# A change to a kernel

A Trainium2 kernel in raw Bass. Each change is traced through the code before it is run; then its result is given, and at the end why.

## The inputs

From the reference program:

~~~python
D_MODEL = 1024
BATCH = 1
SEQ = 128
DEPTH = 1
DEC_BATCH = 1
DEC_SEQ = 512
PAST_LEN = 128
GRID_W = 64
D_RNN = 1024
RNN_HEADS = 16
RNN_HB = D_RNN // RNN_HEADS
CONV_W = 4
RG_C = 8.0
D_POOL = 512
POOL_WINDOWS = (2, 4, 8, 16)
POOL_GROUPS = 4
POOL_GW = D_POOL // POOL_GROUPS
D_IN = 2 * D_RNN + D_POOL + 2 * D_MODEL
PEER_HEADS = 8
PEER_DKEY = 256
PEER_DHALF = PEER_DKEY // 2
N_KEYS = 128
N_EXPERTS = N_KEYS * N_KEYS
PEER_TOPK = 16
PEER_BLOCK = 128
EPS = 1e-6
POS_BASE = 10000.0
kernel_name = 'hybrid_rglru_pool_peer_flow_step'
_drawn_inputs = setup_inputs
def setup_inputs(seed: int = 0) -> dict:
    key = jax.random.key(seed)
    ks = jax.random.split(key, 32)
    f32 = jnp.float32
    def nrm(k, shape, scale):
        return jax.random.normal(k, shape, f32) * scale
    a8 = jax.random.uniform(ks[14], (DEPTH, 2, D_RNN), f32, 0.9, 0.999)
    sig = a8 ** (1.0 / RG_C)
    rg_lambda = jnp.log(sig) - jnp.log1p(-sig)
    return {
        'x_prompt': nrm(ks[0], (BATCH, SEQ, D_MODEL), 1.0),
        'x_sample': nrm(ks[1], (DEC_BATCH, DEC_SEQ, D_MODEL), 1.0),
        'state_rglru': nrm(ks[2], (DEC_BATCH, DEPTH, 2, D_RNN), 0.5),
        'c': nrm(ks[3], (DEC_BATCH, D_MODEL), 1.0),
        'c_ctx': nrm(ks[4], (D_MODEL,), 1.0),
        'norm1_g': 1.0 + nrm(ks[5], (DEPTH, D_MODEL), 0.02),
        'norm2_g': 1.0 + nrm(ks[6], (DEPTH, D_MODEL), 0.02),
        'w_mod': nrm(ks[7], (DEPTH, D_MODEL, 6 * D_MODEL), D_MODEL ** -0.5),
        'b_mod': nrm(ks[8], (DEPTH, 6 * D_MODEL), 0.01),
        'w_in': nrm(ks[9], (DEPTH, D_MODEL, D_IN), D_MODEL ** -0.5),
        'conv_w': nrm(ks[10], (DEPTH, CONV_W, D_RNN), CONV_W ** -0.5),
        'conv_b': nrm(ks[11], (DEPTH, D_RNN), 0.01),
        'rg_wa': nrm(ks[12], (DEPTH, 2, RNN_HEADS, RNN_HB, RNN_HB), RNN_HB ** -0.5),
        'rg_ba': nrm(ks[13], (DEPTH, 2, D_RNN), 0.01),
        'rg_wx': nrm(ks[15], (DEPTH, 2, RNN_HEADS, RNN_HB, RNN_HB), RNN_HB ** -0.5),
        'rg_bx': nrm(ks[16], (DEPTH, 2, D_RNN), 0.01),
        'rg_lambda': rg_lambda,
        'w_up_rnn': nrm(ks[17], (DEPTH, D_RNN, D_MODEL), D_RNN ** -0.5),
        'pool_w': nrm(ks[18], (DEPTH, POOL_GROUPS, POOL_GW, POOL_GW), POOL_GW ** -0.5),
        'pool_b': nrm(ks[19], (DEPTH, D_POOL), 0.01),
        'pool_scale': 1.0 + nrm(ks[20], (DEPTH, D_POOL), 0.02),
        'w_up_pool': nrm(ks[21], (DEPTH, D_POOL, D_MODEL), D_POOL ** -0.5),
        'w_o': nrm(ks[22], (DEPTH, D_MODEL, D_MODEL), D_MODEL ** -0.5),
        'peer_wq': nrm(ks[23], (DEPTH, D_MODEL, PEER_HEADS * PEER_DKEY), D_MODEL ** -0.5),
        'peer_keys': nrm(ks[24], (DEPTH, PEER_HEADS, 2, N_KEYS, PEER_DHALF), PEER_DHALF ** -0.5),
        'peer_u': nrm(ks[25], (DEPTH, N_EXPERTS, D_MODEL), D_MODEL ** -0.5),
        'peer_v': nrm(ks[26], (DEPTH, N_EXPERTS, D_MODEL), 1.0),
        'final_g': 1.0 + nrm(ks[27], (D_MODEL,), 0.02),
    }
def setup_inputs(seed=0):
    import zlib
    import numpy as np
    out = dict(_drawn_inputs(seed))
    spreads = {}
    factors = {'rg_ba': 32.162,
     'rg_bx': 16.334,
     'pool_b': 4.361,
     'pool_scale': 3.482,
     'final_g': 29.426,
     'conv_b': 2.73}
    for name, (base, spread) in spreads.items():
        noise = np.random.default_rng([zlib.crc32(name.encode()), seed]).standard_normal(out[name].shape)
        drawn = base * np.exp(spread * noise) if base else spread * noise
        out[name] = __import__('jax').numpy.asarray(drawn.astype(out[name].dtype))
    for name, factor in factors.items():
        out[name] = (out[name] * factor).astype(out[name].dtype)
    return out
~~~

## The kernel

This version passes the check below. Parts that the changes do not touch are left out, as marked.

~~~python
import concourse.bass as bass
from concourse import mybir
D = 1024
KC = D // 128
TA, TB = 128, 512
T = TA + TB
HALF = T // 2
NT = T // 128
HEADS, TOPK, NKEY = 8, 16, 128
SLOTS = HEADS * TOPK
EPS = 1e-6
RAW, SPL, SBANKS = 4, 2, 2
GAP = 3
W = TA + GAP + TB + 1
WH = W // 2
PADX = 16
PW = PADX + TA + PADX + TB + PADX
BIG = -3.0e38
# ... lines 19 to 26 stand in the diff
S_H1, S_PB, S_A, S_MG, S_H2, S_END = 0, 8, 12, 20, 28, 36
def hold(eng, sem, value, settled):
    eng.wait_ge(sem, value)
    eng.sem_inc(settled, 1)
class Chain:
    def __init__(self, eng, sem, settled):
        self.eng, self.sem, self.settled, self.total, self.base, self.n, self.looping = eng, sem, settled, 0, 0, 0, False
    def enter(self, i, per):
        if not self.looping:
            self.total, self.looping = self.total + self.n, True
        self.base, self.n, self.per = i * per + self.total, 0, per
    def leave(self, times):
        assert self.n == self.per, (self.n, self.per)
        self.total += times * self.per
# ... lines 41 to 52 left out
def build(nc, xT, posT, cT, vecs_d, iota_d, invc_d, gw_d, pw_d, keys_d, wblk, ublk, u_tab, v_tab, ident_d, iota128_d, gel_d, gate_d, yT, st_out):
    f32, f32r, u32 = mybir.dt.float32, mybir.dt.float32r, mybir.dt.uint32
    ALU, ACT, AX = mybir.AluOpType, mybir.ActivationFunctionType, mybir.AxisListType
    ds = bass.ds
    keep = []
    def sb(name, shape, dt=f32):
        g = nc.sbuf_tensor(name, shape, dt)
        t = g.__enter__()
        keep.append(g)
        return t
    def free_to(mark):
        while len(keep) > mark:
            keep.pop().__exit__(None, None, None)
# ... lines 66 to 68 left out
    raw = sb("raw", [128, RAW, D])
    wHi = sb("wHi", [128, SPL, D], f32r)
# ... lines 71 to 74 left out
    ones = sb("ones", [128, 128])
    iota16 = sb("iota16", [128, 16])
    cvec = sb("cvec", [128, KC * 2])
# ... lines 78 to 87 left out
    wf = sb("wf", [128, 2, TB])
    wfHi = sb("wfHi", [128, 2, TB], f32r)
    wfLo = sb("wfLo", [128, 2, TB], f32r)
    free_to(halves_mark)
    hHi = sb("hHi", [128, KC, T], f32r)
    hLo = sb("hLo", [128, KC, T], f32r)
# ... lines 94 to 97 left out
    sq = sb("sq", [128, 2, T])
# ... lines 99 to 113 left out
    free_to(rec_mark)
# ... lines 115 to 121 left out
    free_to(mix_mark)
    aHi = sb("aHi", [128, KC, T], f32r)
    aLo = sb("aLo", [128, KC, T], f32r)
    gy = sb("gy", [128, 2, T])
    sga = gy
    sgb = sb("sgb", [128, 2, T])
# ... lines 128 to 134 stand in the diff
    sw = sb("sw", [128, 2, NKEY])
    s16 = sb("s16", [128, TOPK])
    c16 = sb("c16", [128, TOPK], u32)
    i1f = sb("i1f", [128, 2, NT * TOPK])
    ab = sb("ab", [128, 2, NT * TOPK], u32)
    abf = sb("abf", [128, 2, NT * TOPK])
    esel = abf
    CI = sb("CI", [128, NT * TOPK], u32)
# ... lines 143 to 162 stand in the diff
             "lo_ready prod_done split_free xpp_ready pooled_ready poolmm_done py_ready sp_e sp_ready "
# ... lines 164 to 170 stand in the diff
    s = {n: sem(n) for n in names}
    raw_ld = [sem(f"raw_ld{j}") for j in range(RAW)]
    raw_used = [sem(f"raw_used{j}") for j in range(RAW)]
    psum_free = [sem(f"psum_free{j}") for j in range(4)]
# ... lines 175 to 178 left out
    def vcol(j, n=1):
        return vecs[:, ds(j, n)]
    NSMALL = 10
    @block.sync
    def _(sp_):
        sp_.dma_start(x[:, :, :], xT).then_inc(s["x_ld"], 16)
        for dst, src in ((hs[:, :, 0:TB], posT), (cvec[:, :], cT), (vecs[:, :], vecs_d), (iota16[:, :], iota_d),
# ... lines 186 to 189 left out
        for j in range(RAW):
            sp_.dma_start(raw[:, j, :], wblk[j, :, :]).then_inc(raw_ld[j], 16)
        with sp_.Fori(1, NB // RAW) as i:
            for j in range(RAW):
                sp_.wait_ge(raw_used[j], i)
                sp_.dma_start(raw[:, j, :], wblk[ds(i * RAW + j, 1), :, :].rearrange("a p n -> (a p) n")
                              ).then_inc(raw_ld[j], 16)
        with sp_.Fori(0, NE // RAW) as i:
            for j in range(RAW):
                sp_.wait_ge(raw_used[j], i + B_U // RAW)
                sp_.dma_start(raw[:, j, :], ublk[ds(i * RAW + j, 1), :, :].rearrange("a p n -> (a p) n")
                              ).then_inc(raw_ld[j], 16)
        def value_group(i):
            for j in range(RAW):
                sp_.wait_ge(raw_used[j], i + B_V // RAW)
                sp_.dma_start(raw[:, j, :], v_tab[ds(i * (RAW * 128) + j * 128, 128), :]).then_inc(raw_ld[j], 16)
            if isinstance(i, int):
                for h in range(2):
                    sp_.wait_ge(gel_st[h], 16 * NE // 2)
                    sp_.wait_ge(gate_st[h], 16 * (NT - 1))
            for j in range(4):
                if not isinstance(i, int):
                    sp_.wait_ge(s["wf_ready"], i * 4 + (j - 3))
                for which, src in enumerate((gate_d, gel_d)):
                    sp_.dma_start(gsr[:, j, which, :], src[ds(i * 4 + j, 1), :, :].rearrange("a p n -> (a p) n")
                                  ).then_inc(gs_ld[j], 16)
        value_group(0)
        with sp_.Fori(1, NE // RAW) as i:
            value_group(i)
        sp_.wait_ge(s["st_ready"], 1)
        sp_.dma_start(st_out, stfin[:, :, :]).then_inc(s["st_st"], 16)
        sp_.wait_ge(s["y_ready"], KC)
        sp_.dma_start(yT, hs[:, :, :]).then_inc(s["y_st"], 16)
        sp_.wait_ge(s["st_st"], 16)
# ... lines 224 to 248 stand in the diff
            hold(pool, s["eg_ready"], i + (1 if base == 0 else SLOTS // 8 + 1), s["pool_held"])
        def gather(i, base, n, j, tab):
            hold(pool, s["row_free"], i * n + (base + j + 1), s["pool_held"])
            pool.indirect_dma_start(out=rows[:, j % UR, :], out_offset=None, in_=tab,
                                    in_offset=bass.IndirectOffsetOnAxis(ap=Eg[:, j:j + 1], axis=0)
                                    ).then_inc(row_ld[j % UR], 16)
        pool.wait_ge(s["e_ready"], 1)
# ... lines 256 to 274 stand in the diff
                pe.wait_ge(psum_free[pslot], prior)
            for k in range(kk):
                st = (k == 0)
                for a, (w_, xs) in enumerate(((wHi, (hi, lo)), (wLo, (hi,)))):
                    for b, x_ in enumerate(xs):
                        for h in range(2):
                            last = nc.tensor.matmul(P[pslot][:, h, 0:HALF], w_[:, sl, k * 128:(k + 1) * 128],
# ... lines 282 to 307 stand in the diff
                product(0, B_XP + m, P_XP + m, m % 2, m // 2 if m > 1 else None, hHi, hLo).then_inc(s["prod_done"], 1)
            if m > 0:
                pe.wait_ge(s["pooled_ready"], m)
                if m > 1:
                    pe.wait_ge(s["py_ready"], m - 1)
                for h in range(2):
                    last = nc.tensor.matmul(P[2][:, h, 0:HALF], poolw[:, m - 1, :],
                                            pooled[:, h * HALF:(h + 1) * HALF], start=True, stop=True)
                last.then_inc(s["poolmm_done"], 1)
        def gates(m, d):
# ... lines 318 to 321 left out
            for kind in range(2):
                for h in range(2):
                    last = nc.tensor.matmul(P[2 + kind][:, h, 0:WH], gw[:, (d * 2 + kind) * 8 + m, :],
                                            xc[:, m % 2, h * WH:(h + 1) * WH], start=True, stop=True)
            last.then_inc(s["gates_done"], 1)
        for m in range(KC + 1):
            if m > 0:
                gates(m - 1, 0)
            pr = P_XR + m
            product(0, B_XR + m, pr, pr % 2, pr // 2, hHi, hLo).then_inc(s["prod_done"], 1)
            if m > 0:
                gates(m - 1, 1)
        for m in range(1, KC):
            pr = P_YR + m
            product(0, B_YR + m, pr, pr % 2, pr // 2, hHi, hLo).then_inc(s["prod_done"], 1)
        pe.wait_ge(s["sig_done"], 2 * KC)
        def mix(m):
# ... lines 339 to 358 stand in the diff
            for t in range(NT):
                last = nc.tensor.matmul(P[pr][:, t // 4, (t % 4) * 128:(t % 4 + 1) * 128],
                                        qf[j % 2][:, t * 128:(t + 1) * 128],
                                        keysT[:, ds(i * 4 + j, 1), :].rearrange("p a n -> p (a n)"),
                                        start=True, stop=True)
# ... lines 364 to 370 stand in the diff
            for j in range(4):
                if i * 4 + j < 15:
                    qprod(i, j + 1)
                scores(i, j)
        pe.wait_ge(s["S_ready"], 16)
        for k in range(KC):
            last = nc.tensor.transpose(P[2][:, k // 4, (k % 4) * 128:(k % 4 + 1) * 128], hs[:, k, 0:TA], ident[:, :])
        last.then_inc(s["tr_done"], 1)
        pe.wait_ge(psum_free[0], 30)
        def expert_scores(i, n0, j):
            pe.wait_ge(raw_used[j], i + ((B_U + n0) // 4 + 1))
            pe.wait_ge(s["gel_free"], i * 4 + (n0 + j + 1))
            for k in range(KC):
                for a, (w_, xs) in enumerate(((wHi, (hHi, hLo)), (wLo, (hHi,)))):
                    for b, x_ in enumerate(xs):
                        last = nc.tensor.matmul(P[0][:, j % 2, :], w_[:, j % 2, k * 128:(k + 1) * 128],
                                                x_[:, k, TA:T], start=(k == 0 and a == 0 and b == 0),
                                                stop=(k == KC - 1 and a == 1))
            last.then_inc(s["prod_done"], 1)
# ... lines 390 to 392 left out
        pe.wait_ge(s["sm_ready"], 1)
# ... lines 394 to 397 left out
        last.then_inc(s["tr2_done"], 1)
        with pe.Fori(0, NE // 8) as i:
            for j in range(4):
                expert_scores(i, NE // 2, j)
                for q in range(2):
                    pe.wait_ge(s["oh_ready"], i * 8 + (j * 2 + q + 1))
                    pe.wait_ge(s["bank_free"], i * 8 + (j * 2 + q + 1))
# ... lines 405 to 407 left out
                    last.then_inc(s["gmm_done"], 1)
        def values(i, j, first=False, final=False):
            pe.wait_ge(raw_used[j], i + (B_V // 4 + 1))
            pe.wait_ge(s["wlo_ready"], i * 4 + (j + 1))
# ... lines 412 to 417 left out
            last.then_inc(s["prod_done"], 1)
# ... lines 419 to 423 left out
        for j in range(4):
            values(NE // 4 - 1, j, final=(j == 3))
        pe.wait_ge(s["acc_ready"], 1)
        pe.wait_ge(s["x3_ready"], 1)
        for k in range(KC):
            last = nc.tensor.transpose(P[0][:, k // 4, (k % 4) * 128:(k % 4 + 1) * 128],
                                       acc[:, k * 128:(k + 1) * 128], ident[:, :])
        last.then_inc(s["accT_done"], 1)
        norm_sum(2)
    @block.scalar
    def _(act):
        def actf(out, in_, f, **kw):
            return nc.scalar.activation(out, in_, f, **kw)
        def squares(n):
# ... lines 438 to 447 stand in the diff
                actf(dst[:, ds(k, 1), :], src[:, ds(k, 1), :], ACT.Copy).then_inc(s["hi_ready"], 1)
        def normed(n, scl, sh0):
            act.wait_ge(s["ms_ready"], n + 1)
            actf(rstd[:, :], rstd[:, :], ACT.Sqrt).then_inc(s["std_ready"], 1)
            if scl is None:
                return
            act.wait_ge(s["mod_ready"], n + 1)
            with act.Fori(0, KC) as k:
                act.wait_ge(s["norm_t"], k + (n * KC + 1))
                hk = hs[:, ds(k, 1), :].rearrange("p a n -> p (a n)")
                for g, (c0, c1) in enumerate(((0, TA), (TA, T))):
                    last = actf(hk[:, c0:c1], hk[:, c0:c1], ACT.Identity,
                                scale=scl[:, ds(k, 1), g:g + 1].rearrange("p a n -> p (a n)"),
                                bias=mod[:, ds(k + sh0, 1), g:g + 1].rearrange("p a n -> p (a n)"))
                last.then_inc(s["hF_ready"], 1)
                act.wait_ge(s["hF_ready"], k + (n * KC + 1))
                actf(hHi[:, ds(k, 1), :], hs[:, ds(k, 1), :], ACT.Copy).then_inc(s["hi_ready"], 1)
        act.sem_inc(s["gel_free"], 2)
        act.sem_inc(s["bank_free"], 2)
        act.wait_ge(s["small_ld"], 16 * NSMALL)
        actf(csig[:, :], cvec[:, :], ACT.Sigmoid).then_inc(s["csig_ready"], 1)
        act.wait_ge(s["sp_e"], 1)
        actf(spt[:, 0, :], spt[:, 0, :], ACT.Exp).then_inc(s["act_c"], 1)
# ... lines 471 to 477 stand in the diff
            for (c0, c1, o) in ((0, TA, PADX), (TA, HALF, 2 * PADX), (HALF, T, 2 * PADX)):
                h = c0 // HALF
                last = actf(px[:, c0 + o:c1 + o], P[m % 2][:, h, c0 - h * HALF:c1 - h * HALF], ACT.Copy)
            last.then_inc(psum_free[m % 2], 1)
            act.wait_ge(s["poolmm_done"], m + 1)
            actf(pyf[:, :].rearrange("p (h n) -> p h n", h=2), P[2][:, :, 0:HALF], ACT.Identity,
                 scale=col(V_PS + m), bias=pbias[:, m:m + 1]).then_inc(s["py_ready"], 1)
# ... lines 485 to 490 stand in the diff
            for (c0, c1, o) in ((0, TA, 2), (TA, HALF, 2 + GAP), (HALF, T, 2 + GAP)):
                h = c0 // HALF
                last = actf(xrp[:, m % 2, c0 + o:c1 + o], P[m % 2][:, h, c0 - h * HALF:c1 - h * HALF], ACT.Copy)
            last.then_inc(psum_free[m % 2], 1)
        def sigs(m, d):
# ... lines 496 to 498 left out
            actf(gr[d][:, :, :], P[2][:, :, 0:WH], ACT.Sigmoid, bias=col(V_BA + d * 8 + m)).then_inc(s["act_c"], 1)
            actf(gi[d][:, :, :], P[3][:, :, 0:WH], ACT.Sigmoid, bias=col(V_BX + d * 8 + m)).then_inc(s["sig_done"], 1)
# ... lines 501 to 503 left out
        for m in range(KC):
# ... lines 505 to 507 left out
            sigs(m, 1)
            act.wait_ge(s["act_c"], 1 + 4 * m + 2)
            for d in range(2):
                actf(gr[d][:, :, :], gr[d][:, :, :], ACT.Tanh, scale=sp4[:, d * 8 + m:d * 8 + m + 1]
                     ).then_inc(s["act_c"], 1)
# ... lines 513 to 520 stand in the diff
            actf(gy[:, m % 2, :].rearrange("p (h n) -> p h n", h=2), P[m % 2][:, :, 0:HALF],
                 ACT.Gelu_apprx_tanh).then_inc(psum_free[m % 2], 1)
# ... lines 523 to 541 stand in the diff
            actf(qf[j % 2][:, :].rearrange("p (h n) -> p h n", h=2), P[j % 2][:, :, 0:HALF], ACT.Copy
# ... lines 543 to 553 stand in the diff
                q_out(j + 1)
            s_out(j)
        act.wait_ge(s["tr_done"], 1)
# ... lines 557 to 562 stand in the diff
            actf(gel[:, h, :], P[0][:, h, :], ACT.Gelu_apprx_tanh).then_inc(s["gel_free"], 1)
            act.wait_ge(s["gel_free"], i * 4 + (n0 + j + 3))
            act.dma_start(gel_d[ds(i * 4 + (n0 + j), 1), :, :].rearrange("a p n -> (a p) n"), gel[:, h, :]
                          ).then_inc(gel_st[h], 16)
        for j in range(4):
            gelu_out(0, 0, j)
        with act.Fori(1, NE // 8) as i:
# ... lines 570 to 572 left out
        actf(SC[:, :], SCm[:, :], ACT.Exp).then_inc(s["exp_ready"], 1)
        def gates_out(t, half):
            if not isinstance(t, int):
                act.wait_ge(gate_st[half], t * 16)
                act.sem_inc(s["act_held"], 1)
            with act.Fori(0, 2) as i:
                for j in range(4):
                    ib = i + (t * 4 + half * 2)
                    gelu_out(ib, NE // 2, j)
                    for q in range(2):
                        act.wait_ge(s["gmm_done"], ib * 8 + (j * 2 + q + 1))
                        dst = stage[:, :, ds(i * 32 + (half * 64 + j * 8 + q * 4), 4)].rearrange("p n t -> p t n")
                        actf(dst, P[1][:, q, :].rearrange("p (t n) -> p t n", t=4), ACT.Copy
                             ).then_inc(s["bank_free"], 1)
            act.wait_ge(s["bank_free"], t * 32 + (half * 16 + 18))
            act.dma_start(gate_d[:, :, ds(t * 128 + half * 64, 64)].rearrange("n p t -> p n t"),
                          stage[:, :, half * 64:(half + 1) * 64]).then_inc(gate_st[half], 16)
        gates_out(0, 0)
        gates_out(0, 1)
        with act.Fori(1, 4) as t:
            gates_out(t, 0)
# ... lines 594 to 604 stand in the diff
    @block.vector
    def _(dve):
        V = nc.vector
        ch = Chain(dve, s["dve_c"], s["dve_held"])
        def los(n0, n, dst, hi, src):
            with dve.Fori(0, n) as k:
# ... lines 611 to 618 stand in the diff
            ch.wait()
        def scale(dst, m_sc, vg, ready):
            for g in range(2):
                last = V.scalar_tensor_tensor(out=dst[:, :, g], in0=mod[:, m_sc:m_sc + KC, g], scalar=1.0,
                                              in1=vecs[:, vg:vg + KC], op0=ALU.add, op1=ALU.mult)
            last.then_inc(ready, 1)
        def inv_rms(n):
            dve.wait_ge(s["sq_used"], (n + 1) * KC)
            V.tensor_scalar(rstd[:, :].rearrange("p (h n) -> p h n", h=2), P[2][:, :, 0:HALF], 1.0 / D, EPS,
                            ALU.mult, ALU.add).then_inc(s["ms_ready"], 1)
            dve.wait_ge(s["std_ready"], n + 1)
            ch.step(V.reciprocal(rstd[:, :], rstd[:, :]))
        def normed(n):
            with dve.Fori(0, KC) as k:
                V.tensor_tensor(hs[:, ds(k, 1), :].rearrange("p a n -> p (a n)"),
                                x[:, ds(k, 1), :].rearrange("p a n -> p (a n)"), rstd[:, :], ALU.mult
                                ).then_inc(s["norm_t"], 1)
        V.memset(ones[:, :], 1.0).then_inc(s["ones_ready"], 1)
# ... lines 637 to 639 left out
        V.tensor_tensor(x[:, :, TA:T], x[:, :, TA:T], hs[:, :, 0:TB], ALU.add).then_inc(s["x_ready"], 1)
        dve.wait_ge(s["csig_ready"], 1)
        V.tensor_tensor(cvec[:, :], cvec[:, :], csig[:, :], ALU.mult).then_inc(s["c_ready"], 1)
# ... lines 643 to 646 left out
        dve.wait_ge(s["act_c"], 1)
# ... lines 648 to 650 left out
        ch.step(V.tensor_tensor(z_, z_, e_, ALU.mult))
        ch.step(V.tensor_tensor(z2, z_, z_, ALU.mult))
        ch.step(V.tensor_scalar(e_, z2, 1.0 / 17.0, 1.0 / 15.0, ALU.mult, ALU.add))
        for n in (13, 11, 9, 7, 5, 3, 1):
            ch.step(V.tensor_tensor(e_, e_, z2, ALU.mult))
            ch.step(V.tensor_scalar(e_, e_, 1.0 / n, None, ALU.add))
        ch.step(V.tensor_tensor(e_, e_, z_, ALU.mult))
        ch.step(V.tensor_scalar(z_, lam, -1.0, 0.0, ALU.mult, ALU.max))
        ch.step(V.scalar_tensor_tensor(out=sp[:, :], in0=e_, scalar=2.0, in1=z_, op0=ALU.mult, op1=ALU.add))
        V.tensor_scalar(sp4[:, :], sp[:, :], 4.0, None, ALU.mult).then_inc(s["sp_ready"], 1)
# ... lines 661 to 667 stand in the diff
        for m in range(4):
            dve.wait_ge(psum_free[m % 2], m // 2 + 1)
            src, dst = px, ps1
            step = 0
# ... lines 672 to 695 left out
        def conv(m):
            dve.wait_ge(psum_free[m % 2], P_XR // 2 + m // 2 + 1)
# ... lines 698 to 709 left out
        def direction(m, d):
# ... lines 711 to 733 left out
            if m == KC - 1 and d == 1:
                ins.then_inc(s["st_ready"], 1)
# ... lines 736 to 744 left out
        for m in range(KC):
            dve.wait_ge(psum_free[m % 2], P_YR // 2 + m // 2 + 1)
            V.tensor_tensor(hs[:, m, :], hs[:, m, :], gy[:, m % 2, :], ALU.mult).then_inc(s["a_ready"], 1)
        dve.wait_ge(s["a_ready"], KC)
        los(S_A, KC, aLo, aHi, hs)
        with dve.Fori(0, KC // 2) as i:
            for b in range(2):
                m = i * 2 + b
                dve.wait_ge(psum_free[0], m + 11)
                dve.wait_ge(s["prod_done"], m * 4 + (P_MIX + 2))
                V.tensor_tensor(tm1.rearrange("p (h n) -> p h n", h=2), P[1][:, :, 0:HALF],
# ... lines 756 to 770 stand in the diff
            for (c0, c1, g) in ((0, TA, 0), (TA, HALF, 1), (HALF, T, 1)):
                h = c0 // HALF
                last = V.scalar_tensor_tensor(out=x[:, m, c0:c1], in0=P[pr][:, h, c0 - h * HALF:c1 - h * HALF],
                                              scalar=mod[:, 16 + m, g:g + 1], in1=x[:, m, c0:c1],
# ... lines 775 to 794 stand in the diff
                    V.tensor_copy(sw[:, 0, :], sv[0])
                    ch.step(V.tensor_copy(sw[:, 1, :], sv[1]))
                    each(lambda p: V.max(v8[:, p, 0:8], sw[:, p, :]))
                    each(lambda p: V.max_index(i8[:, p, 0:8], v8[:, p, 0:8], sw[:, p, :]))
# ... lines 799 to 801 left out
                    V.tensor_copy(i1f[:, 0:2, ds(t * TOPK, TOPK)], i8[:, 0:2, :])
# ... lines 803 to 820 left out
                for p in range(2):
                    o4 = oh[:, p, :].rearrange("p (t a b) -> p t a b", t=NT, a=TOPK)
                    i4 = i1f[:, p, :].rearrange("p (t b) -> p t b", t=NT).unsqueeze(2).broadcast_to(
                        [128, NT, TOPK, TOPK])
                    ins = V.tensor_tensor(o4, o4, i4, ALU.mult)
                sel.step(ins)
                for p in range(2):
                    sel.link(V.tensor_reduce(esel[:, p, :], ohs[p], AX.X, ALU.add))
                sel.wait()
                for p in range(2):
                    last = V.tensor_copy(keysel[:, p, :].rearrange("p (t s) -> p t s", t=NT)[:, :, ds(h * TOPK, TOPK)],
# ... lines 832 to 837 stand in the diff
        scm3 = SCm[:, :].rearrange("p (g k) -> p g k", k=TOPK)
        V.tensor_tensor(scm3, sc3, sc3[:, :, 0:1].broadcast_to([128, NT * HEADS, TOPK]), ALU.subtract
                        ).then_inc(s["scm_ready"], 1)
        V.scalar_tensor_tensor(out=E[:, :], in0=keysel[:, 0, 0:SLOTS], scalar=float(NKEY), in1=keysel[:, 1, 0:SLOTS],
                               op0=ALU.mult, op1=ALU.add).then_inc(s["e_ready"], 1)
# ... lines 843 to 845 left out
        V.tensor_tensor(sc3, sc3, den[:, :].unsqueeze(2).broadcast_to([128, NT * HEADS, TOPK]), ALU.mult
                        ).then_inc(s["sm_ready"], 1)
        dve.sem_inc(s["row_free"], UR)
        dve.wait_ge(s["tr2_done"], 1)
        V.tensor_copy(keysel[:, :, TA:T], P[1][:, :, :])
        ch.step(V.tensor_copy(SC[:, TA:T], P[3][:, 0, :]))
        dve.wait_ge(s["htok_ready"], 1)
        with dve.Fori(0, NE // 8) as i:
            for j in range(4):
                for q in range(2):
                    dve.wait_ge(s["bank_free"], i * 8 + (j * 2 + q + 1))
# ... lines 857 to 863 left out
                    last.then_inc(s["oh_ready"], 1)
# ... lines 865 to 870 left out
        dve.wait_ge(s["row_free"], SLOTS + UR)
# ... lines 872 to 875 left out
        with dve.Fori(0, NE // 4) as i:
            for j in range(4):
                dve.wait_ge(gs_ld[j], i * 32 + 32)
                V.tensor_tensor(wf[:, j % 2, :], gsr[:, j, 0, :], gsr[:, j, 1, :], ALU.mult).then_inc(s["wf_ready"], 1)
                dve.wait_ge(row_ld[j], i * 16 + (SLOTS // UR * 16 + 16))
                dve.wait_ge(s["row_free"], i * 4 + (SLOTS + UR + j - 1))
                a_ = acc[:, :] if j % 2 == 0 else accB[:, :]
                V.scalar_tensor_tensor(out=a_, in0=rows[:, j, :], scalar=wgt[:, ds(i * 4 + j, 1)], in1=a_,
                                       op0=ALU.mult, op1=ALU.add).then_inc(s["row_free"], 1)
                dve.wait_ge(s["whi_ready"], i * 4 + (j + 1))
                V.tensor_tensor(wfLo[:, j % 2, :], wf[:, j % 2, :], wfHi[:, j % 2, :].bitcast(f32), ALU.subtract
                                ).then_inc(s["wlo_ready"], 1)
        dve.wait_ge(s["row_free"], 2 * SLOTS + UR)
        V.tensor_tensor(acc[:, :], acc[:, :], accB[:, :], ALU.add).then_inc(s["acc_ready"], 1)
        dve.wait_ge(s["prod_done"], P_V + NE)
# ... lines 891 to 900 left out
        with dve.Fori(0, KC) as k:
            V.scalar_tensor_tensor(out=hs[:, ds(k, 1), :].rearrange("p a n -> p (a n)"),
                                   in0=x[:, ds(k, 1), :].rearrange("p a n -> p (a n)"),
                                   scalar=vecs[:, ds(k + V_FG, 1)], in1=rstd[:, :],
                                   op0=ALU.mult, op1=ALU.mult).then_inc(s["y_ready"], 1)
    block.__exit__(None, None, None)
def layout(inputs):
# ... lines 908 to 912 left out
    def blocks(w, order=None):
        K, M = w.shape
        b = w.reshape(K // 128, 128, M // 128, 128).transpose(2, 1, 0, 3).reshape(M // 128, 128, K)
        return b
# ... lines 917 to 932 left out
    iota = np.broadcast_to(np.arange(16, dtype=np.float32), (128, 16))
    t_all = []
    for L in (TA, TB):
        t = np.arange(L)
        t_all.append([np.minimum(t + w // 2, L) - np.maximum(t - w // 2, 0) for w in (2, 4, 8, 16)])
    cnt = np.concatenate([np.array(t_all[0]), np.array(t_all[1])], 1)
    invc = np.broadcast_to((1.0 / cnt).astype(np.float32)[None], (128, 4, T))
    gw = np.zeros((128, 2, 2, 8, 128), np.float32)
    for kind, name in enumerate(("rg_wa", "rg_wx")):
        w = a[name][0].reshape(2, 8, 2, 64, 64)
        for hh in range(2):
            gw[hh * 64:(hh + 1) * 64, :, kind, :, hh * 64:(hh + 1) * 64] = w[:, :, hh].transpose(2, 0, 1, 3)
    gw = gw.reshape(128, 32, 128)
    pw = a["pool_w"][0].transpose(1, 0, 2)
    keysT = a["peer_keys"][0].reshape(16, NKEY, 128).transpose(2, 0, 1)
# ... lines 948 to 956 stand in the diff
               iota128=np.broadcast_to(np.arange(128, dtype=np.float32), (128, 128)))
    return {k: c_(v, dtype=np.float32) for k, v in out.items()}
def kernel(**inputs):
    import numpy as np
# ... lines 961 to 966 left out
    args.append(nc.dram_tensor("gel_scratch", (NE, 128, TB), f32, kind="Internal").ap())
    args.append(nc.dram_tensor("gate_scratch", (NE, 128, TB), f32, kind="Internal").ap())
# ... lines 969 to 975 left out
~~~

## The check

Each version is built for the chip and then run in the instruction-level simulator with its race detector on. The run must end, and the outputs must be finite and agree with the reference within bounds. A version can fail by a data race, a semaphore race, a deadlock, NaN or inf, wrong values, a read of memory that it has not written, or a refusal by the build. The simulator fills memory that was never written with NaN and refuses most reads of bytes that still belong to an earlier tile.

## Change 1, to the kernel above

~~~diff
--- before.py
+++ after.py
@@ -19,8 +19,7 @@
 UR = 4
 V_N1, V_N2, V_BMOD, V_CW, V_CB, V_BA, V_BX, V_LAM, V_PB, V_PS, V_FG, V_ST, V_END = (
     0, 8, 16, 64, 96, 104, 120, 136, 152, 156, 160, 168, 184)
-B_MOD1, B_XP, B_XR, B_YR, B_MIX, B_G1, B_WO, B_MOD2, B_WQ, NB = (
-    0, 16, 20, 28, 36, 68, 76, 84, 108, 124)
+B_MOD1, B_XP, B_XR, B_YR, B_MIX, B_WO, B_WQ, NB = 0, 16, 20, 28, 36, 100, 108, 124
 NE = 128
 B_U, B_V = NB, NB + NE
 P_XP, P_XR, P_YR, P_MIX, P_WO, P_WQ, P_U, P_V = 0, 4, 12, 20, 52, 60, 76, 204
@@ -128,7 +127,7 @@
     tm1, tm2 = sq[:, 0, :], sq[:, 1, :]
     free_to(base_mark)
     qf = [sq[:, 0, :], sq[:, 1, :]]
-    S = sb("S", [128, 4, NT * NKEY])
+    S01 = sb("S01", [128, 4, NT * NKEY])
     v8 = sb("v8", [128, 2, TOPK])
     i8 = sb("i8", [128, 2, TOPK], u32)
     cand = sb("cand", [128, TOPK * TOPK])
@@ -143,20 +142,23 @@
     oh = sb("oh", [128, 2, NT * TOPK * TOPK])
     free_to(stage_mark)
     stage = sb("stage", [128, NKEY, 128])
+    SCm = sb("SCm", [128, NT * SLOTS])
     keysel = sb("keysel", [128, 2, NT * SLOTS])
     SC = sb("SC", [128, NT * SLOTS])
-    SCm = sb("SCm", [128, NT * SLOTS])
+    htok = sb("htok", [128, D])
+    gel = sb("gel", [128, 2, TB])
+    late_mark = len(keep)
+    S27 = sb("S27", [128, 12, NT * NKEY])
+    free_to(late_mark)
     den = sb("den", [128, NT * HEADS])
     E = sb("E", [128, SLOTS], u32)
     Eg = sb("Eg", [128, 8], u32)
-    htok = sb("htok", [128, D])
     accB = sb("accB", [128, D])
     rows = sb("rows", [128, UR, D])
     actv = sb("actv", [128, SLOTS])
     wgt = sb("wgt", [128, SLOTS])
     ohB = sb("ohB", [128, 2, 4, 128])
     ohA = sb("ohA", [128, 2, 4, 128])
-    gel = sb("gel", [128, 2, TB])
     acc = htok
     P = [nc.psum_tensor(f"P{b}", [128, 2, 512], f32).__enter__() for b in range(4)]
     names = ("x_ld small_ld x_ready ones_ready csig_ready c_ready sq_done sq_used ssq_done ms_ready std_ready norm_t hF_ready hi_ready "
@@ -164,7 +166,7 @@
              "conv_done gates_done sig_done gates_act dir_done hsum_ready gy_ready a_ready sgb_ready merged_ready "
              "x2_ready qf_ready score_done S_ready head_done scm_ready exp_ready tr_done htok_ready "
              "e_ready row_free act_ready gel_ready wgt_ready acc_ready accT_done x3_ready "
-             "y_ready y_st st_st st_ready sel_c dve_c act_c pool_c mod_ready pool_held dve_held act_held eg_ready acc_c gel_free bank_free gmm_done oh_ready sm_ready tr2_done trs_ready wf_ready whi_ready wlo_ready").split()
+             "y_ready y_st st_st st_ready sel_c dve_c act_c pool_c mod_ready pool_held dve_held w_hi act_held eg_ready acc_c gel_free bank_free gmm_done oh_ready sm_ready tr2_done trs_ready wf_ready whi_ready wlo_ready").split()
     gel_st = [sem(f"gel_st{j}") for j in range(2)]
     gate_st = [sem(f"gate_st{j}") for j in range(2)]
     gs_ld = [sem(f"gs_ld{j}") for j in range(4)]
@@ -224,25 +226,13 @@
         sp_.wait_ge(s["y_st"], 16)
     @block.gpsimd
     def _(pool):
-        def split(i, blk, prod, j):
-            pool.wait_ge(raw_ld[j], (i + blk // 4 + 1) * 16)
-            if prod + j >= SPL:
-                pool.wait_ge(s["prod_done"], i * 4 + (prod + j - SPL + 1))
-            pool.sem_inc(s["pool_held"], 1)
-            pool.tensor_copy(wHi[:, j % 2, :], raw[:, j, :]).then_inc(s["pool_c"], 1)
-            pool.wait_ge(s["pool_c"], i * 4 + (prod + j + 1))
+        def low(i, prod, j):
+            pool.wait_ge(s["w_hi"], i * 4 + (prod + j + 1))
             pool.tensor_tensor(wLo[:, j % 2, :], raw[:, j, :], wHi[:, j % 2, :].bitcast(f32),
                                ALU.subtract).then_inc(raw_used[j], 1)
-        def splits(blk, prod, n):
-            with pool.Fori(0, n // 4) as i:
-                for j in range(4):
-                    split(i, blk, prod, j)
-        for j in range(4):
-            split(0, B_XP, P_XP, j)
-        splits(B_XR, P_XR, B_G1 - B_XR)
-        splits(B_WO, P_WO, 8)
-        splits(B_WQ, P_WQ, 16)
-        splits(B_U, P_U, NE // 2)
+        with pool.Fori(0, (P_U + NE // 2) // 4) as i:
+            for j in range(4):
+                low(i, 0, j)
         def indices(i, base, n):
             hold(pool, s["row_free"], i * n + (base + UR), s["pool_held"])
             pool.tensor_copy(Eg[:, 0:n], E[:, ds(i * n + (base % SLOTS), n)]).then_inc(s["eg_ready"], 1)
@@ -256,19 +246,19 @@
         with pool.Fori(0, NE // 8) as i:
             indices(i, 0, 8)
             for j in range(4):
-                split(i, B_U + NE // 2, P_U + NE // 2, j)
+                low(i, P_U + NE // 2, j)
                 gather(i, 0, 8, 2 * j, u_tab)
                 gather(i, 0, 8, 2 * j + 1, u_tab)
         with pool.Fori(0, NE // 4) as i:
             indices(i, SLOTS, 4)
             for j in range(4):
-                split(i, B_V, P_V, j)
+                low(i, P_V, j)
                 gather(i, SLOTS, 4, j, v_tab)
     @block.tensor
     def _(pe):
         def cols(t2, k, h):
             return t2[:, k, h * HALF:(h + 1) * HALF]
-        def product(i, blk, prod, pslot, prior, hi, lo, kk=KC, per=2, lo_at=None):
+        def product(i, blk, prod, pslot, prior, hi, lo, kk=KC):
             j, sl = blk % 4, prod % 2
             pe.wait_ge(raw_used[j], i + (blk // 4 + 1))
             if prior is not None:
@@ -282,26 +272,27 @@
                                                     cols(x_, k, h), start=(st and a == 0 and b == 0),
                                                     stop=(k == kk - 1 and a == 1))
             return last
+        def norm_part(n, k):
+            pe.wait_ge(s["sq_done"], n * KC + k + 1)
+            for h in range(2):
+                last = nc.tensor.matmul(P[2][:, h, 0:HALF], ones[:, :], sq[:, k % 2, h * HALF:(h + 1) * HALF],
+                                        start=(k == 0), stop=(k == KC - 1))
+            last.then_inc(s["sq_used"], 1)
         def norm_sum(n):
             for k in range(KC):
-                pe.wait_ge(s["sq_done"], n * KC + k + 1)
-                for h in range(2):
-                    last = nc.tensor.matmul(P[2][:, h, 0:HALF], ones[:, :], sq[:, k % 2, h * HALF:(h + 1) * HALF],
-                                            start=(k == 0), stop=(k == KC - 1))
-                last.then_inc(s["sq_used"], 1)
-        def modulation(blk, m0, n):
-            with pe.Fori(0, n // 4) as i:
-                for j in range(4):
-                    pe.wait_ge(raw_ld[j], (i + blk // 4 + 1) * 16)
-                    for k in range(KC):
-                        last = nc.tensor.matmul(P[3][:, 1, ds((i * 4 + m0 + j) * 2, 2)],
-                                                raw[:, j, k * 128:(k + 1) * 128],
-                                                cvec[:, 2 * k:2 * k + 2], start=(k == 0), stop=(k == KC - 1))
-                    last.then_inc(raw_used[j], 1)
+                norm_part(n, k)
+        def modulation(i, use, m, j):
+            pe.wait_ge(raw_ld[j], use * 16 + 16)
+            for k in range(KC):
+                last = nc.tensor.matmul(P[3][:, 1, ds(m * 2, 2)], raw[:, j, k * 128:(k + 1) * 128],
+                                        cvec[:, 2 * k:2 * k + 2], start=(k == 0), stop=(k == KC - 1))
+            last.then_inc(raw_used[j], 1)
         pe.wait_ge(s["ones_ready"], 1)
         pe.wait_ge(s["c_ready"], 1)
         norm_sum(0)
-        modulation(B_MOD1, 0, 16)
+        with pe.Fori(0, 4) as i:
+            for j in range(4):
+                modulation(i, i, i * 4 + j, j)
         pe.wait_ge(s["lo_ready"], S_PB)
         for m in range(5):
             if m < 4:
@@ -339,20 +330,24 @@
             for j, (hi, lo, kk) in enumerate(((hHi, hLo, 8), (aHi, aLo, 8), (hHi, hLo, 8), (pbHi, pbLo, 4))):
                 if j == 1:
                     pe.wait_ge(s["lo_ready"], S_MG)
-                product(m, B_MIX + j, P_MIX + j, j, m + (10 if j < 2 else 0), hi, lo, kk).then_inc(s["prod_done"], 1)
-        with pe.Fori(0, KC) as m:
+                product(m * 2, B_MIX + j, P_MIX + j, (0, 1, 2, 1)[j],
+                        (m + 10, m * 2 + 10, m, m * 2 + 11)[j], hi, lo, kk).then_inc(s["prod_done"], 1)
+        mix(0)
+        for j in range(4):
+            modulation(0, B_MIX // 4 + 1, 16 + j, j)
+        with pe.Fori(1, KC) as m:
             mix(m)
-        pe.wait_ge(s["merged_ready"], KC)
-        modulation(B_G1, 16, 8)
+            for j in range(4):
+                modulation(m, m * 2 + (B_MIX // 4 + 1), m * 4 + (16 + j), j)
         pe.wait_ge(s["lo_ready"], S_H2)
-        with pe.Fori(0, 2) as i:
-            for j in range(4):
-                product(i, B_WO + j, P_WO + j, j % 2, i * 2 + (18 + j // 2), hHi, hLo).then_inc(s["prod_done"], 1)
-        norm_sum(1)
-        modulation(B_MOD2, 24, 24)
+        for m in range(KC):
+            product(0, B_WO + m, P_WO + m, m % 2, 18 + 8 * (m % 2) + m // 2, hHi, hLo).then_inc(s["prod_done"], 1)
+            if m:
+                norm_part(1, m - 1)
+        norm_part(1, KC - 1)
         pe.wait_ge(s["lo_ready"], S_END)
         def scores(i, j):
-            pe.wait_ge(psum_free[j % 2], i * 2 + (22 + j // 2 + 1))
+            pe.wait_ge(psum_free[j % 2], i * 2 + (22 + 8 * (j % 2) + j // 2 + 1))
             pr = 2 + j % 2
             if i * 4 + j >= 2:
                 pe.wait_ge(s["S_ready"], i * 4 + j - 1)
@@ -364,7 +359,7 @@
             last.then_inc(s["score_done"], 1)
         def qprod(i, j):
             jj = j % 4
-            product(i if j < 4 else i + 1, B_WQ + jj, P_WQ + jj, j % 2, i * 2 + (22 + j // 2), hHi, hLo
+            product(i if j < 4 else i + 1, B_WQ + jj, P_WQ + jj, j % 2, i * 2 + (22 + 8 * (j % 2) + j // 2), hHi, hLo
                     ).then_inc(s["prod_done"], 1)
         qprod(0, 0)
         for i in range(4):
@@ -438,10 +433,19 @@
             for k in range(KC):
                 c = n * KC + k
                 if n == 1:
-                    act.wait_ge(psum_free[k % 2], 18 + k // 2 + 1)
+                    w_hi(P_WO + k + 2)
+                    act.wait_ge(psum_free[k % 2], 18 + 8 * (k % 2) + k // 2 + 1)
                 if c >= 2:
                     act.wait_ge(s["sq_used"], c - 1)
                 actf(sq[:, k % 2, :], x[:, k, :], ACT.Square).then_inc(s["sq_done"], 1)
+        def w_hi(p, j=None, use=None, sl=None, first=False):
+            if j is None:
+                j, sl, first = p % 4, p % 2, p < SPL
+                use = (p - P_XP + B_XP) // 4 if p < P_WO else (p - P_WO + B_WO) // 4
+            act.wait_ge(raw_ld[j], use * 16 + 16)
+            if not first:
+                act.wait_ge(s["prod_done"], p - 1)
+            actf(wHi[:, sl, :], raw[:, j, :], ACT.Copy).then_inc(s["w_hi"], 1)
         def his(n0, n, dst, src, ready, r0):
             with act.Fori(0, n) as k:
                 act.wait_ge(ready, k + (r0 + 1))
@@ -471,7 +475,10 @@
         act.wait_ge(s["x_ready"], 1)
         squares(0)
         normed(0, scl1, 0)
+        w_hi(0)
+        w_hi(1)
         for m in range(4):
+            w_hi(P_XP + m + 2)
             act.wait_ge(s["prod_done"], m + 1)
             if m >= 1:
                 act.wait_ge(s["pooled_ready"], m)
@@ -485,6 +492,7 @@
             act.wait_ge(s["py_ready"], m + 1)
             actf(pbHi[:, m, :], pyf[:, :], ACT.Copy).then_inc(s["hi_ready"], 1)
         def xr_out(m):
+            w_hi(P_XR + m + 2)
             act.wait_ge(s["prod_done"], P_XR + m + 1)
             if m >= 2:
                 act.wait_ge(s["conv_done"], m - 1)
@@ -513,8 +521,11 @@
             act.wait_ge(s["act_c"], 1 + 4 * m + 4)
             for d in range(2):
                 actf(gs[d][:, :, :], gr[d][:, :, :], ACT.Sqrt).then_inc(s["gates_act"], 1)
+        w_hi(P_YR + 2)
         act.wait_ge(s["dir_done"], 2 * KC)
         for m in range(KC):
+            if m:
+                w_hi(P_YR + m + 2)
             act.wait_ge(s["prod_done"], P_YR + m + 1)
             if m >= 2:
                 act.wait_ge(s["a_ready"], m - 1)
@@ -523,19 +534,26 @@
         his(S_A, KC, aHi, hs, s["a_ready"], 0)
         with act.Fori(0, KC // 2) as i:
             for b in range(2):
-                act.wait_ge(s["prod_done"], (i * 2 + b) * 4 + (P_MIX + 1))
+                m = i * 2 + b
+                u = i * 4 + (B_MIX // 4 + 2 * b)
+                w_hi(m * 4 + (P_MIX + 2), 2, u, 0)
+                act.wait_ge(s["prod_done"], m * 4 + (P_MIX + 1))
                 if b:
                     act.wait_ge(s["merged_ready"], i * 2 + b)
                 actf(sga[:, b, :].rearrange("p (h n) -> p h n", h=2), P[0][:, :, 0:HALF], ACT.Sigmoid
                      ).then_inc(psum_free[0], 1)
-                act.wait_ge(s["prod_done"], (i * 2 + b) * 4 + (P_MIX + 3))
+                w_hi(m * 4 + (P_MIX + 3), 3, u, 1)
+                act.wait_ge(s["prod_done"], m * 4 + (P_MIX + 3))
                 actf(sgb[:, b, :].rearrange("p (h n) -> p h n", h=2), P[2][:, :, 0:HALF], ACT.Sigmoid
                      ).then_inc(psum_free[2], 1)
+                w_hi(m * 4 + (P_MIX + 4), 0, u + 2, 0)
+                w_hi(m * 4 + (P_MIX + 5), 1, u + 2, 1)
         act.wait_ge(s["prod_done"], P_WO)
         his(S_MG, KC, hHi, hs, s["merged_ready"], 0)
         squares(1)
         normed(1, scl2, 24)
         def q_out(j):
+            w_hi(P_WQ + j + 2)
             act.wait_ge(s["prod_done"], P_WQ + j + 1)
             if j >= 2:
                 act.wait_ge(s["score_done"], j - 1)
@@ -543,11 +561,10 @@
                  ).then_inc(psum_free[j % 2], 1)
         def s_out(j):
             act.wait_ge(s["score_done"], j + 1)
-            if j >= 4:
-                act.wait_ge(s["head_done"], (j - 4) // 2 + 1)
             pr = 2 + j % 2
-            actf(S[:, j % 4, 0:512], P[pr][:, 0, :], ACT.Copy)
-            actf(S[:, j % 4, 512:640], P[pr][:, 1, 0:128], ACT.Copy).then_inc(s["S_ready"], 1)
+            S_ = S01[:, j, :] if j < 4 else S27[:, j - 4, :]
+            actf(S_[:, 0:512], P[pr][:, 0, :], ACT.Copy)
+            actf(S_[:, 512:640], P[pr][:, 1, 0:128], ACT.Copy).then_inc(s["S_ready"], 1)
         q_out(0)
         for j in range(16):
             if j < 15:
@@ -557,6 +574,8 @@
         actf(htok[:, :].rearrange("p (h n) -> p h n", h=2), P[2][:, :, :], ACT.Copy).then_inc(s["htok_ready"], 1)
         def gelu_out(i, n0, j):
             h = j % 2
+            jj = (j + 2) % 4
+            w_hi(i * 4 + (P_U + n0 + j + 2), jj, i + ((B_U + n0 + j + 2) // 4), h)
             act.wait_ge(s["prod_done"], i * 4 + (P_U + n0 + j + 1))
             if not (isinstance(i, int) and n0 + j < 2):
                 act.wait_ge(gel_st[h], i * 32 + (n0 + j) // 2 * 16)
@@ -594,11 +613,17 @@
             gates_out(t, 1)
         act.wait_ge(s["act_ready"], 1)
         actf(wgt[:, :], actv[:, :], ACT.Gelu_apprx_tanh).then_inc(s["gel_ready"], 1)
-        with act.Fori(0, NE // 4) as i:
-            for j in range(4):
-                act.wait_ge(s["wf_ready"], i * 4 + (j + 1))
-                act.wait_ge(s["prod_done"], i * 4 + (P_V + j - 1))
-                actf(wfHi[:, j % 2, :], wf[:, j % 2, :], ACT.Copy).then_inc(s["whi_ready"], 1)
+        def value_halves(i, j):
+            if not (isinstance(i, int) and j < 2):
+                w_hi(i * 4 + (P_V + j), j, i + B_V // 4, j % 2)
+            act.wait_ge(s["wf_ready"], i * 4 + (j + 1))
+            act.wait_ge(s["prod_done"], i * 4 + (P_V + j - 1))
+            actf(wfHi[:, j % 2, :], wf[:, j % 2, :], ACT.Copy).then_inc(s["whi_ready"], 1)
+        for j in range(4):
+            value_halves(0, j)
+        with act.Fori(1, NE // 4) as i:
+            for j in range(4):
+                value_halves(i, j)
         act.wait_ge(s["x3_ready"], 2)
         squares(2)
         normed(2, None, 0)
@@ -611,8 +636,8 @@
                 dve.wait_ge(s["hi_ready"], k + (n0 + 1))
                 V.tensor_tensor(dst[:, ds(k, 1), :], src[:, ds(k, 1), :], hi[:, ds(k, 1), :].bitcast(f32),
                                 ALU.subtract).then_inc(s["lo_ready"], 1)
-        def mods(n, blk, m0, cnt):
-            dve.wait_ge(raw_used[3], (blk + cnt) // 4)
+        def mods(use, m0, cnt):
+            dve.wait_ge(raw_used[3], use)
             for g in range(2):
                 ch.link(V.tensor_tensor(mod[:, m0:m0 + cnt, g], P[3][:, 1, 2 * m0 + g:2 * (m0 + cnt):2],
                                         vecs[:, V_BMOD + m0:V_BMOD + m0 + cnt], ALU.add))
@@ -661,7 +686,7 @@
         V.tensor_tensor(pbias[:, :], vecs[:, V_PB:V_PB + 4], vecs[:, V_PS:V_PS + 4], ALU.mult)
         V.memset(px[:, :], 0.0).then_inc(s["xpp_ready"], 1)
         inv_rms(0)
-        mods(0, B_MOD1, 0, 16)
+        mods(B_XP // 4, 0, 16)
         scale(scl1, 8, V_N1, s["mod_ready"])
         normed(0)
         los(S_H1, KC, hLo, hHi, hs)
@@ -756,15 +781,14 @@
                                 sga[:, b, :].rearrange("p (h n) -> p h n", h=2), ALU.mult).then_inc(psum_free[1], 1)
                 dve.wait_ge(psum_free[2], m + 1)
                 dve.wait_ge(s["prod_done"], m * 4 + (P_MIX + 4))
-                V.tensor_tensor(tm2.rearrange("p (h n) -> p h n", h=2), P[3][:, :, 0:HALF],
-                                sgb[:, b, :].rearrange("p (h n) -> p h n", h=2), ALU.mult).then_inc(psum_free[3], 1)
-                dve.wait_ge(psum_free[1], m + 11)
-                dve.wait_ge(psum_free[3], m + 1)
+                V.tensor_tensor(tm2.rearrange("p (h n) -> p h n", h=2), P[1][:, :, 0:HALF],
+                                sgb[:, b, :].rearrange("p (h n) -> p h n", h=2), ALU.mult).then_inc(psum_free[1], 1)
+                dve.wait_ge(psum_free[1], m * 2 + 12)
                 V.tensor_tensor(hs[:, ds(m, 1), :].rearrange("p a n -> p (a n)"), tm1, tm2, ALU.add
                                 ).then_inc(s["merged_ready"], 1)
                 dve.wait_ge(s["merged_ready"], m + 1)
         los(S_MG, KC, hLo, hHi, hs)
-        mods(1, B_G1, 16, 8)
+        mods(B_WO // 4, 16, 32)
         for m in range(KC):
             pr = m % 2
             dve.wait_ge(s["prod_done"], P_WO + m + 1)
@@ -775,20 +799,23 @@
                                               op0=ALU.mult, op1=ALU.add)
             last.then_inc(psum_free[pr], 1)
         inv_rms(1)
-        mods(2, B_MOD2, 24, 24)
         scale(scl2, 32, V_N2, s["mod_ready"])
         normed(1)
         los(S_H2, KC, hLo, hHi, hs)
         sel = Chain(dve, s["sel_c"], s["dve_held"])
         HC = NT * TOPK
-        with dve.Fori(0, HEADS // 2) as hh:
+        def head_pair(hh):
             sel.enter(hh, 2 * 7)
             for par in range(2):
                 h = hh * 2 + par
                 hold(dve, s["S_ready"], hh * 4 + (2 * par + 2), s["dve_held"])
                 with dve.Fori(0, NT) as t:
                     ch.enter(hh * (2 * NT) + (t + par * NT), 13)
-                    sv = [S[:, par * 2 + p, ds(t * NKEY, NKEY)] for p in range(2)]
+                    if isinstance(hh, int):
+                        sv = [S01[:, par * 2 + p, ds(t * NKEY, NKEY)] for p in range(2)]
+                    else:
+                        sv = [S27[:, ds(hh * 4 + (par * 2 + p - 4), 1), ds(t * NKEY, NKEY)]
+                              .rearrange("p a n -> p (a n)") for p in range(2)]
                     def each(fn):
                         ins = [fn(p) for p in range(2)]
                         ch.step(ins[-1])
@@ -832,6 +859,9 @@
                                          esel[:, p, :].rearrange("p (t s) -> p t s", t=NT))
                 last.then_inc(s["head_done"], 1)
             assert sel.n == sel.per
+        head_pair(0)
+        with dve.Fori(1, HEADS // 2) as hh:
+            head_pair(hh)
         dve.wait_ge(s["head_done"], HEADS)
         ch.leave(HEADS * NT)
         sc3 = SC[:, :].rearrange("p (g k) -> p g k", k=TOPK)
@@ -948,9 +978,10 @@
     win, wmod = blocks(a["w_in"][0]), blocks(a["w_mod"][0])
     up_r, up_p = blocks(a["w_up_rnn"][0]), blocks(a["w_up_pool"][0])
     up_p = np.concatenate([up_p, np.zeros_like(up_p)], -1)
-    mix = np.stack([win[20:28], up_r, win[28:36], up_p], 1).reshape(32, 128, D)
-    w_all = np.concatenate([wmod[0:16], win[16:20], win[0:8], win[8:16], mix, wmod[16:24], blocks(a["w_o"][0]),
-                            wmod[24:48], blocks(a["peer_wq"][0])], 0)
+    mix = np.stack([win[20:28], up_r, win[28:36], up_p], 1)
+    mix = np.concatenate([mix, wmod[16:48].reshape(8, 4, 128, D)], 1).reshape(64, 128, D)
+    w_all = np.concatenate([wmod[0:16], win[16:20], win[0:8], win[8:16], mix, blocks(a["w_o"][0]),
+                            blocks(a["peer_wq"][0])], 0)
     ub = blocks(a["peer_u"][0].T)
     out = dict(xT=xT, posT=posT, cT=cT, vecs=vecs, iota=iota, invc=invc, gw=gw, pw=pw, keysT=keysT, wblk=w_all, ublk=ub,
                u_tab=a["peer_u"][0], v_tab=a["peer_v"][0], ident=np.eye(128, dtype=np.float32),
~~~

### Trace

1. Hunks in order.
 - Block constants: `B_G1` and `B_MOD2` go, `B_MIX` grows to 64 blocks.
 - `S` becomes `S01` (4 slots) and `S27` (12); `S27` shares bytes with `den` … `ohA`; `SCm`, `htok`, `gel` move.
 - Semaphore `w_hi` is added.
 - Pool `split` becomes `low`; ScalarE `w_hi()` writes `wHi`.
 - PE: `modulation` moves inside the mix loop, mix j=3 moves from `P[3]` to `P[1]`, `norm_part` interleaves with WO, `psum_free[1]` is renumbered.
 - ScalarE gets `w_hi` calls in each phase; `s_out` loses its `head_done` wait.
 - DVE: `mods` merge, `tm2` reads `P[1]`, `head_pair` peels trip 0. Host `w_all` is reordered.

2. Block arithmetic. 16+4+8+8+64+8+16 = 124 = `NB`. The host stacks per m four mix blocks, then `wmod[16+4m:20+4m]`; `modulation` writes columns `m*4+(16+j)`, so m=0 gives 16..19 and m=7 gives 44..47. `mods(B_WO // 4, 16, 32)` reads exactly 16..47. These agree.

3. Does every `low` meet its own high half? Pool runs p=0..139 (35 trips), 140..203, then 204..331. ScalarE issues: 0 and 1; 2..5 in XP; 6..13 in `xr_out`; 14; 15..21 in YR; per m 22+4m..25+4m, ending at 53; 54..61 in `squares(1)`; 62..77 in `q_out`; 78..141 and 142..205 in `gelu_out`; 206..331 in `value_halves`. No gap and no repeat, so `w_hi >= p+1` means half p.

4. Are `use`, slot and half right? p=20: (20+16)//4 = 9, matching block 36. Mix m=7: `u+2` = 9+14+2 = 25, matching block 100, slots 0 and 1, halves 0 and 1. p=60: 108//4 = 27. p=76: 124//4 = 31. Gelu last, ib=15, j=3, n0=64: p=205, use 15+193//4 = 63, which is `B_V//4`. All match.

5. Can `wHi` or `wLo` be overwritten early? `act.wait_ge(s["prod_done"], p - 1)` means product p-2 is complete, and that product waited on `raw_used` from its `low`. `low(p)` waits for `w_hi(p)`, so `wLo` inherits this order. ScalarE waits `raw_ld` before reading `raw`, and SP refills only after `low` posts `raw_used`, which follows `w_hi`. Ordered both ways.

6. `raw_used` has two incrementers in mix. Pool raises slot j to 2m+10; SP's next load waits for that; PE modulation waits `raw_ld` for use 2m+10, then raises it to 2m+11; the next `w_hi` needs the following load. The increments alternate through the load. `product(m*2, …)` waits 2m+10. After m=7 the count is 25, `mods`' wait; PE matmuls complete in program order, so j=3 covers the others. No semaphore race.

7. Mix deadlock? ScalarE at m has halves 20+4m and 21+4m done. It waits for product 20+4m, writes `sga`; waits for product 21+4m, writes half 23+4m; waits for product 22+4m, writes `sgb`; then half 24+4m needs a load after modulation m. Modulation m follows product 23+4m, whose half exists, and whose `P[1]` wait 2m+11 is met by DVE `tm1`, needing only `sga`. No cycle.

8. PSUM in mix. `psum_free[1]` starts at 10 and grows by 2 per m: j=1 waits 2m+10, j=3 waits 2m+11, DVE waits 2m+12 before the add. `P[0]` waits m+10, `P[2]` waits m. `P[3][:, 1]` was last read by `sigs`; PE waits `sig_done` 16 beforehand. Its next other writer is `scores`, behind `S_END`, after `mods` on DVE. Each modulation's `start` clears bits in the bank, not data, as the Trainium skill's PSUM page states, so finished columns stay. No bank conflict.

9. WO counts. `psum_free[0]` is 18 and `psum_free[1]` is 26, matching `18 + 8*(m%2)`. After WO: 22 and 30, matching `scores` and `qprod`; after queries slot 0 is 30, as `pe.wait_ge(psum_free[0], 30)` asks. PE order is product 0, 1, norm 0, product 2. Norm m-1 needs square m-1, which needs half 53+m and x column m-1; half 53+m waits for product 51+m only. At k=2 `sq_used >= 9` needs norm 0, already issued before product 2. Closes.

10. XP, XR, YR and queries. In XP m=0 ScalarE waits `poolmm_done` 1, behind product 1, whose half was written beforehand. In `q_out(j)` half 62+j waits for product 60+j, the same product that the copy awaits; qprod j+2 then finds its half. The half for p=12, issued by PE inside the gate loop, comes from `xr_out(6)`. The unseen ScalarE ordering lines around `xr_out` are unchanged.

11. Expert and value phases. `w_hi(p+2)` waits for product p, which `gelu_out` awaits next anyway. Pool's `low` at expert e now also depends on stage copies of e-3, hence DVE's one-hots for e-3, which need rows gathered for earlier experts. Those gathers precede on Pool. The first pass ends at half 141 without needing `low(140)`, so Pool's wait for `e_ready` does not block it. Values: half 206 waits for product 204, needing `wlo_ready` 1, from `whi_ready` 1 and row 0, gathered before `low(206)`. No cycle.

12. `S27` bytes: 12·640·4 = 30720. The later tiles total 160+512+32+4096+16384+512+512+4096+4096 = 30400, so the end moves by about 320 bytes; the full total cannot be formed. Who writes those bytes while heads read? Gathers and `Eg` follow `e_ready`; `E` follows `head_done` 8. `htok` and `gel`, which ScalarE now writes during selection, lie before `late_mark`. `stage` overlays `S01`; its writes come after the Exp over `SCm`, behind the subtraction that follows the heads. Lines placing `den` and `accB` writes are partly left out.

13. Dropping `head_done` from `s_out`: each j has its own slot; `S27` index `hh*4+(par*2+p-4)` runs 0..11. Reads hold on `S_ready` hh·4+2·par+2. `Chain.enter` adds prior counts only once; the second tracing keeps `total` and sets base hh·14, so trip 0 and trips 1..3 continue one count. `ch` uses hh·10+t+5·par, covering 0..39, matching `leave(HEADS * NT)`.

14. Operands: a ScalarE Copy from fp32 SBUF into f32r already fills `hHi`, so `wHi` is the same kind; Pool touches only SBUF.

15. No fault stands. The riskiest new access is ScalarE writing `wHi` ahead of PE and Pool, closed by `prod_done >= p - 1` and `w_hi >= p + 1`. Residual risk is the unprinted space total and omitted lines. The forecast is that it passes.

Verdict before the run: it passes the check (chance of passing: 80 in 100).

### Result

The version passed the check.

## Why change 1 passed

A near version deadlocked:

~~~text
DeadlockException: Deadlock detected!
simulate(): machine quiescent with 19 timeline(s) still parked — deadlock:
  core 0 I-2210: parked on SemWait { wait: SyncWait { sync_type: semaphore, id: 188, ant_name: Some("raw_used1"), wait_mode: sem_ge_reg, wait_value: None, wait_reg: Some("PE_tmp_2152") }, receive_overhead_ns: 12 }
  core 0 I-272: parked on SemWait { wait: SyncWait { sync_type: semaphore, id: 169, ant_name: Some("w_hi"), wait_mode: sem_ge_reg, wait_value: None, wait_reg: Some("Pool_tmp_269") }, receive_overhead_ns: 35 }
[cut]
~~~

From that version to this one:

~~~diff
--- before.py
+++ after.py
@@ -273,11 +273,13 @@
                                                     stop=(k == kk - 1 and a == 1))
             return last
+        def norm_part(n, k):
+            pe.wait_ge(s["sq_done"], n * KC + k + 1)
+            for h in range(2):
+                last = nc.tensor.matmul(P[2][:, h, 0:HALF], ones[:, :], sq[:, k % 2, h * HALF:(h + 1) * HALF],
+                                        start=(k == 0), stop=(k == KC - 1))
+            last.then_inc(s["sq_used"], 1)
         def norm_sum(n):
             for k in range(KC):
-                pe.wait_ge(s["sq_done"], n * KC + k + 1)
-                for h in range(2):
-                    last = nc.tensor.matmul(P[2][:, h, 0:HALF], ones[:, :], sq[:, k % 2, h * HALF:(h + 1) * HALF],
-                                            start=(k == 0), stop=(k == KC - 1))
-                last.then_inc(s["sq_used"], 1)
+                norm_part(n, k)
         def modulation(i, use, m, j):
             pe.wait_ge(raw_ld[j], use * 16 + 16)
@@ -339,8 +341,9 @@
                 modulation(m, m * 2 + (B_MIX // 4 + 1), m * 4 + (16 + j), j)
         pe.wait_ge(s["lo_ready"], S_H2)
-        with pe.Fori(0, 2) as i:
-            for j in range(4):
-                product(i, B_WO + j, P_WO + j, j % 2, i * 2 + (18 + 8 * (j % 2) + j // 2), hHi, hLo).then_inc(s["prod_done"], 1)
-        norm_sum(1)
+        for m in range(KC):
+            product(0, B_WO + m, P_WO + m, m % 2, 18 + 8 * (m % 2) + m // 2, hHi, hLo).then_inc(s["prod_done"], 1)
+            if m:
+                norm_part(1, m - 1)
+        norm_part(1, KC - 1)
         pe.wait_ge(s["lo_ready"], S_END)
         def scores(i, j):
~~~

The easiest place to break is the loop between `squares(1)` and the PE during the WO products. ScalarE now makes the high halves there: `w_hi(P_WO + k + 2)` stands before each square, and from c = 8 + k it also waits `sq_used >= c - 1`. At k = 2 that is 9, so the first norm sum of this round must be complete before ScalarE reaches k = 3 and writes half 57. The line that keeps it right is `norm_part(1, m - 1)` inside the product loop: PE issues norm 0 after product 1, before product 2.

The near version issued all eight products and then `norm_sum(1)`. There PE finishes products 52 to 56 and stops at product 57 (m = 5, slot 1), waiting for `raw_used1` to reach 27. Pool's `low` for p = 57 waits for `w_hi` at 58. ScalarE is held at k = 2 on `sq_used` 9, which only the norm behind product 59 could raise. The message shows the first two waits, on `raw_used1` and `w_hi`; it omits register values and ScalarE's entry, so those come from the code. The deciding rule is code order: each engine's waits hold everything it issues later.

The trace in hindsight. The forecast was right, and step 9 decided it: "At k=2 `sq_used >= 9` needs norm 0, already issued before product 2" is the real protection, with correct numbers. Step 15 instead ranked the `wHi` overwrite as riskiest.

Step 7, "needing only `sga`": `tm1` also waits `prod_done` at m*4 + 22, met by product 21+4m. Step 9, "waits for product 51+m only": `w_hi` also waits `raw_ld`. Neither changes the outcome.

Steps 10, 11 and 12 partly rest on left-out lines: those around `xr_out`, the one-hot loop, and the writes and overlays. The simulator pass settles the space and ordering doubts for that run; a chip run is not run.

To carry over. When an engine takes over producing an operand inside a loop that also waits on the consumer's later results, run that wait by trip number. Check that the consumer issues the awaited work before the product needing the next operand.
